# A change to a kernel

A Trainium2 kernel in raw Bass. Each change is traced through the code before it is run; then its result is given, and at the end why.

## The inputs

From the reference program:

~~~python
D_MODEL = 1024
BATCH = 1
SEQ = 512
DEPTH = 2
CHUNK = 64
N_A_LAYERS = DEPTH // 2
N_B_LAYERS = DEPTH - N_A_LAYERS
SSM_EXPAND = 2
D_INNER = SSM_EXPAND * D_MODEL
SSM_HEAD_DIM = 64
SSM_HEADS = D_INNER // SSM_HEAD_DIM
SSM_GROUPS = 8
SSM_HEADS_PER_GROUP = SSM_HEADS // SSM_GROUPS
D_STATE = 128
D_CONV = 4
CONV_DIM = D_INNER + 2 * SSM_GROUPS * D_STATE
D_IN_PROJ = 2 * D_INNER + 2 * SSM_GROUPS * D_STATE + SSM_HEADS
DT_MIN = 1e-3
DT_MAX = 1e-1
SB_HEADS = 16
SB_HEAD_DIM = D_MODEL // SB_HEADS
SB_WIDTH = SB_HEADS * SB_HEAD_DIM
Q_BLOCK = 128
D_FF = 4 * D_MODEL
DEEPNORM_ALPHA = (2 * DEPTH) ** 0.25
DEEPNORM_BETA = (8 * DEPTH) ** -0.25
LN_EPS = 1e-5
RMS_EPS = 1e-5
DEPTH_2 = 1
HEAD_DIM = 64
RWKV_HEADS = 8
RWKV_WIDTH = RWKV_HEADS * HEAD_DIM
ATT_HEADS = 8
ATT_WIDTH = ATT_HEADS * HEAD_DIM
IDX_HEADS = 8
IDX_DIM = 64
DECAY_RANK = 64
AAA_RANK = 64
GATE_RANK = 128
MAX_TOPK = 256
ROPE_THETA = 10000.0
D_FF_2 = ((8 * D_MODEL // 3 + 255) // 256) * 256
def setup_inputs(seed=0):
    out = dict(first_inputs(seed))
    for name, value in second_inputs(seed + 1).items():
        if name != "x":
            out[name + "_2"] = value
    return out
def setup_inputs(seed=0):
    import zlib
    import numpy as np
    out = dict(_drawn_inputs(seed))
    spreads = {}
    factors = {'ssm_conv_b': 2.854, 'k_k_2': 46.237, 'k_a_2': 2.833, 'lnx_g_2': 3.516, 'lnx_b_2': 24.234}
    for name, (base, spread) in spreads.items():
        noise = np.random.default_rng([zlib.crc32(name.encode()), seed]).standard_normal(out[name].shape)
        drawn = base * np.exp(spread * noise) if base else spread * noise
        out[name] = __import__('jax').numpy.asarray(drawn.astype(out[name].dtype))
    for name, factor in factors.items():
        out[name] = (out[name] * factor).astype(out[name].dtype)
    return out
~~~

## The kernel

This version passes the check below. Parts that the changes do not touch are left out, as marked.

~~~python
import itertools
import math
from contextlib import ExitStack
from dataclasses import dataclass
import numpy as np
import concourse.bass as bass
from concourse import mybir
F32 = mybir.dt.float32
F32R = mybir.dt.float32r
ALU = mybir.AluOpType
ACT = mybir.ActivationFunctionType
AX_X = mybir.AxisListType.X
P = 128
SEQ = 512
NT = SEQ // P
# ... lines 16 to 32 left out
SSM_GROUPS = 8
HPG = SSM_HEADS // SSM_GROUPS
# ... lines 35 to 47 left out
NHEAD = 8
# ... lines 49 to 63 left out
class Gemm:
    def __init__(self, kit, w, k_tiles, c0, cols, feature, k_from=0, banks=BANKS, apart=1, shift=0,
                 by_tile=False):
        self.kit, self.feature, self.banks, self.apart = kit, feature, banks, apart
# ... lines 68 to 86 left out
    def tensor(self, pe, x, after=None, norm=None):
        kit = self.kit
        i, tile = self.chunk0, self.tile0
        for j, (n, blocks) in enumerate(self.parts):
            tiles = -(-n // P) if self.feature else NT
            if j == 0 and norm is not None:
# ... lines 93 to 95 left out
                if after is not None:
                    after(j)
                continue
            for _ in self.part(pe, x, i, tile, n, blocks):
# ... lines 100 to 102 left out
            if after is not None:
                after(j)
    def part(self, pe, x, i, tile, n, blocks):
        kit = self.kit
# ... lines 107 to 109 left out
        for b, m in order:
# ... lines 111 to 118 left out
            for k in range(nk):
                xk = x(k0 + k)
                pairs = ((w.high, xk.high), (w.low, xk.high), (w.high, xk.low))
                for q, (wp, xp) in enumerate(pairs):
                    first = b == 0 and k == 0 and q == 0
                    last = b == len(blocks) - 1 and k == nk - 1 and q == 2
                    if self.feature:
                        mm = pe.matmul(out, wp[:, k, m * P:m * P + rows], xp, start=first, stop=last)
                    else:
                        mm = pe.matmul(out, xp[:, m * P:(m + 1) * P], wp[:, k, 0:n], start=first, stop=last)
            if b == len(blocks) - 1:
                mm.then_inc(kit.tile_ready, 1)
            elif m == tiles - 1:
# ... lines 132 to 139 left out
    def token_halves(self, pe, x, norm):
        kit = self.kit
        n, blocks = self.parts[0]
        last = len(blocks) - 1
        order = [(b, t) for b in range(len(blocks)) for t in range(2)]
        order += [(0, 2), (1, 2), (0, 3), (1, 3)] + [(b, t) for b in range(2, len(blocks)) for t in (2, 3)]
        for b, t in order:
# ... lines 147 to 157 left out
            for k in range(nk):
                xk = x(k0 + k)
                for q, (wp, xp) in enumerate(((w.high, xk.high), (w.low, xk.high), (w.high, xk.low))):
                    mm = pe.matmul(out, xp[:, t * P:(t + 1) * P], wp[:, k, 0:n], start=b == 0 and k == 0 and q == 0,
                                   stop=b == last and k == nk - 1 and q == 2)
            if b == last:
                mm.then_inc(kit.tile_ready, 1)
            elif t == NT - 1:
                mm.then_inc(kit.part_used, 1)
            if t == 1 and b in (0, last):
                norm.turn(pe, 2 if b == 0 else 3)
        for n, blocks in self.parts[1:]:
            for _ in self.part(pe, x, self.chunk0 + len(blocks), self.tile0 + NT, n, blocks):
                pass
    def halves(self, pe, x, n, blocks, norm):
        kit = self.kit
        half = SEQ // 2
        for s in range(2):
            norm.wait_read(pe, 2 * s + 1)
            cols = slice(s * half, (s + 1) * half)
            for b, (k0, nk) in enumerate(blocks):
# ... lines 179 to 182 left out
                for m in range(n // P):
# ... lines 184 to 187 left out
                    for k in range(nk):
                        xk = x(k0 + k)
                        for q, (wp, xp) in enumerate(((w.high, xk.high), (w.low, xk.high), (w.high, xk.low))):
                            first = b == 0 and k == 0 and q == 0
                            last = b == len(blocks) - 1 and k == nk - 1 and q == 2
                            mm = pe.matmul(out, wp[:, k, m * P:(m + 1) * P], xp[:, cols], start=first, stop=last,
# ... lines 194 to 196 left out
                    elif s == 1 and m == n // P - 1:
# ... lines 198 to 208 left out
class Project:
    def __init__(self, kit, w, k_tiles, k_from=0, by_column=None, tail=TAIL, after=None):
        self.kit, self.by_column, self.after = kit, by_column, after
# ... lines 212 to 234 left out
    def products(self, pe, x, i, k0, nk, t, n, first, last):
        kit = self.kit
        w = kit.split_ring[i % SPLIT]
        out = kit.psum[:, self.bank(2 * t + n), :]
        for k in range(nk):
            xk = x(k0 + k)
            for q, (wp, xp) in enumerate(((w.high, xk.high), (w.low, xk.high), (w.high, xk.low))):
                mm = pe.matmul(out, xp[:, t * P:(t + 1) * P], wp[:, k, :], start=first and k == 0 and q == 0,
                               stop=last and k == nk - 1 and q == 2)
        return mm
    def start_tile(self, pe, t, n):
        tile = self.tile0 + 2 * t + n
        if self.after is not None:
            for i in range(self.after.count):
                if self.after.bank(i) == self.bank(2 * t + n):
                    self.after.wait_free(pe, i)
        elif tile - self.phase0 >= BANKS:
            pe.wait_ge(self.kit.tile_free, tile - BANKS + 1)
    def tensor(self, pe, x, before=None, norm=None):
        kit = self.kit
        i = self.chunk0
        core = self.by_column
        for n in range(2 if core is not None else 0):
            for b, (k0, nk) in enumerate(self.head):
# ... lines 259 to 272 left out
        for b, (k0, nk) in enumerate(self.head if core is None else []):
            for n in range(2):
# ... lines 275 to 277 left out
                for t in range(NT) if self.after is None else (2, 3, 0, 1):
# ... lines 279 to 283 left out
        for t in range(NT):
            for n in range(2):
                for b, (k0, nk) in enumerate(self.tail):
# ... lines 287 to 293 left out
                    last = b == len(self.tail) - 1
                    mm = self.products(pe, x, c, k0, nk, t, n, b == 0 and not self.head, last)
                    if last:
                        mm.then_inc(kit.tile_ready, 1)
                    elif t == NT - 1:
# ... lines 299 to 319 left out
class Kit:
# ... lines 321 to 323 left out
        self.psum = self.tensor_psum("psum", [P, BANKS, WIDE])
# ... lines 325 to 344 left out
    def split_chunks(self, pool, upto):
        for i in range(self.split_done, min(upto, len(self.chunks))):
            _, _, nk, _, n = self.chunks[i]
# ... lines 348 to 365 left out
def over(ap, n):
    return ap.unsqueeze(len(ap.shape)).broadcast_to(list(ap.shape) + [n])
# ... lines 368 to 377 left out
class Norm:
    def __init__(self, kit, m, gemm, alpha, mode, eps, gain=None, final=None):
        self.kit, self.m, self.gemm, self.alpha, self.mode, self.gain = kit, m, gemm, alpha, mode, gain
# ... lines 381 to 419 left out
    def stats(self, dve, step, t):
# ... lines 421 to 431 left out
        if self.mode in ("rms", "last"):
# ... lines 433 to 436 left out
    def inverse(self, dve, step, t, root):
        m = self.m
        dve.wait_ge(self.s_std, self.root0 + self.roots * t + root + 1)
        r, w, ms = m.rstd[:, t:t + 1], m.std[:, t:t + 1], m.ms[:, t:t + 1]
        step(dve.reciprocal(r, w))
        step(dve.tensor_scalar(w, r, r, ms, ALU.mult, ALU.mult))
        step(dve.tensor_scalar(w, w, -0.5, 1.5, ALU.mult, ALU.add))
        step(dve.tensor_scalar(r, r, w, None, ALU.mult))
        return r
    def vector(self, dve):
        m = self.m
        step = self.kit.vector_chain(dve)
        for t in range(NT):
# ... lines 450 to 453 left out
            if self.mode in ("ln", "ln+rms"):
                step(dve.scalar_tensor_tensor(out=ht, in0=ht, scalar=m.mv[:, t, 0:1], in1=m.rows[:, 0, :],
                                              op0=ALU.subtract, op1=ALU.mult))
                r = self.inverse(dve, step, t, 0)
                ins = dve.scalar_tensor_tensor(out=ht, in0=ht, scalar=r, in1=m.rows[:, 1, :], op0=ALU.mult, op1=ALU.add)
                if self.both:
# ... lines 460 to 466 left out
                    self.inverse(dve, step, t, 1)
                    dve.engine_nop().then_inc(self.s_sq, 1)
            elif self.mode == "rms":
                r = self.inverse(dve, step, t, 0)
                ins = dve.tensor_scalar(m.unit[:, t, :], ht, r, None, ALU.mult)
            else:
                r = self.inverse(dve, step, t, 0)
# ... lines 474 to 481 left out
    def scalar(self, act):
        m = self.m
        def root(t):
# ... lines 485 to 487 left out
            if self.both:
# ... lines 489 to 492 left out
                act.activation(junk, m.h[:, t, :].rearrange("p (n c) -> p n c", n=2), ACT.Square,
# ... lines 494 to 524 left out
def project_norm(nc, kit, m, w, k_tiles, x, alpha, tag, gain=None, mode="ln", eps="ln", late=False, merged=False):
    g = Project(kit, w, k_tiles, by_column=m.core if late else None, tail=2 if merged else TAIL,
                after=m.merge_last if merged else None)
# ... lines 528 to 530 left out
    def vector(dve):
        if late:
# ... lines 533 to 540 left out
    kit.norm = norm
# ... lines 542 to 558 left out
def mlp(nc, kit, m, w1, w2, tag, mode="ln", eps="ln", gain=None):
# ... lines 560 to 562 left out
    before = kit.norm
# ... lines 564 to 575 left out
    def scalar(act):
        norm.rows(act, *m.ln_rows[tag])
        for n in range(2 * HALF):
# ... lines 579 to 587 left out
            act.activation(m.hid.high[:, n % HALF, :], m.relu_tmp[:, n % 2, :], ACT.Square).then_inc(s_high, 1)
# ... lines 589 to 605 left out
    kit.norm = norm
    return tensor, vector, scalar, gpsimd
def load_parameters(m, a, sp):
    at = 0
    for name, n in ROWS:
        sp.dma_start(m.par_rows[at:at + n, 0, :], a[name].rearrange("(r c) -> r c", c=P)).then_inc(m.parameter_rows_landed, 16)
        at += n
    sp.dma_start(m.par_rows[:, 1, :], a["conv_w"].rearrange("j (r c) -> (j r) c", c=P)).then_inc(m.parameter_rows_landed, 16)
    for n, ap in enumerate((a["dt_bias"], a["a_log"], a["ssm_d"])):
# ... lines 615 to 626 left out
class Inlet:
    gemm: object
    first: int
# ... lines 630 to 634 left out
def mamba_in(nc, kit, m, a):
# ... lines 636 to 640 left out
    kit.phase_tile0 = kit.tiles
# ... lines 642 to 658 left out
    PARAMETERS, TURNED_DT, SUMS = 2 * NT + 1, 2 * NT + 2, 2 * NT + 3
    LANDED = 16 * (len(ROWS) + 4)
    nrow = sum(n for _, n in ROWS)
# ... lines 662 to 692 left out
    def tensor(pe):
        first, small, wide = (g.stream(pe, m.x_tile) for g in (g0, gd, g1))
        def go_on(stream, n):
            for _ in range(n):
                next(stream)
        def turn_x(n):
            t, feats, _ = x_block(n)
# ... lines 700 to 741 left out
        go_on(first, 8)
        turn_parameters()
        go_on(first, 8)
        go_on(small, ROUNDS // NT)
        for j in range(len(g1.parts)):
            at = [11, 12, 14, 15] if j == 0 else [4, 7, 10, 13]
            for r in range(ROUNDS):
# ... lines 749 to 752 left out
                if r in at and 4 * j + at.index(r) < TURNED:
                    turn(4 * j + at.index(r))
# ... lines 755 to 811 left out
    def scalar(act):
# ... lines 813 to 817 left out
        def time_steps():
# ... lines 819 to 827 left out
            cs, end = kit.psum[:, 7, 0:P], kit.psum[:, 7, P:2 * P]
            act.activation(m.cs_cols[:, :, :].rearrange("p a b -> p (a b)"), cs, ACT.Copy)
            act.activation(m.ecs[:, :, :].rearrange("p a b -> p (a b)"), cs, ACT.Exp)
            act.activation(m.eend[:, :, :].rearrange("p a b -> p (a b)"), end, ACT.Exp).then_inc(s_exp, 1)
# ... lines 832 to 834 left out
        for n in range(2 * NT):
            _, feats, cols = x_block(n)
# ... lines 837 to 850 left out
    def gpsimd(pool):
        base = Chain(pool, s_base)
        fills = [(m.ident, 0.0), (m.ones, 1.0), (m.upper, 1.0), (m.upper_strict, 1.0),
                 (m.halves, 0.0), (m.eps_mem[:, 0:1], LN_EPS),
                 (m.eps_mem[:, 1:2], NORM_EPS), (m.eps_mem[:, 2:3], LNX_EPS), (m.eps_mem[:, 3:4], RMS_EPS),
                 (m.eps_mem[:, 4:5], 1.0), (m.neg_ones, -1.0), (m.neg_lower, -1.0)]
        for ap, v in fills:
            base.mark(pool.memset(ap, v))
        base.wait()
        cut = Chain(pool, s_sel)
        cut.mark(pool.affine_select(out=m.ident[:, :], in_=m.ident[:, :], compare_op=ALU.not_equal, fill=1.0, base=0,
                                    pattern=[[-1, P]], channel_multiplier=1))
        cut.wait()
        kit.split_chunks(pool, 6)
        more_constants(kit, m, pool)
        kit.split_chunks(pool, g1.last_chunk + SPLIT)
    return tensor, vector, scalar, gpsimd
class StateSpaceCore:
    PART = 2 * NT
    STEPS = NT * SSM_GROUPS
    GW = HPG * 64
    SUMS, DECAYS, OUTPUTS, TURNS = 1, 3, 5, 7
    AHEAD, LONGER = 6, (1, 3, 4, 8, 12, 15, 19, 22, 26, 29)
    CONVOLVED = {1: 1, 3: 2, 4: 3}
    LAST_SILU = 6
    def __init__(self, nc, kit, m, a):
        self.kit, self.m, self.a = kit, m, a
        self.inlet = m.inlet
        self.g = Gemm(kit, a["w_in"], KD, 0, D_INNER, False, banks=NT, apart=2, shift=2)
        self.pieces = [2 + (i in self.LONGER) for i in range(self.STEPS)]
        assert self.AHEAD + sum(self.pieces) == 5 * 4 * NT
        self.over = []
        for j in range(SSM_GROUPS // 2):
            at = [i for i in range(self.STEPS) if self.AHEAD + sum(self.pieces[:i + 1]) >= 4 * NT * (j + 2)]
            self.over.append(at[0])
        self.s_dec = kit.sem("decay_exponents_ready")
        self.s_fall = kit.sem("decay_fall_ready")
        self.s_e = kit.sem("decay_matrix_ready")
        self.s_cb = kit.sem("cb_ready")
        self.s_mix = kit.sem("mix_matrix_ready")
        self.s_xw = kit.sem("weighted_x_ready")
        self.s_skip = kit.sem("skip_term_ready")
        self.s_y = kit.sem("chunk_products_ready")
        self.s_new = kit.sem("chunk_state_added")
        self.s_fold = kit.sem("chunk_output_added")
        self.s_gated = kit.sem("gated_ready")
        self.s_ss = kit.sem("squares_summed")
        self.s_rms = kit.sem("group_inverse_step")
        self.s_norm = kit.sem("y_normed")
        self.s_tr = kit.sem("y_transposed")
        self.s_yh = kit.sem("y_high_ready")
        self.s_yl = kit.sem("y_low_ready")
    def split(self, i):
        j, p = i // self.PART, i % self.PART
        return p // 2, 2 * j + p % 2
    def states(self, i):
        return sum(1 for n in range(i) if self.split(n)[0] < NT - 1)
    def x(self, c, g):
        return self.m.y[:, c, g * self.GW:(g + 1) * self.GW]
    def by_head(self, ap):
        return ap.rearrange("p (h d) -> p h d", d=64)
    def heads(self, g):
        return slice(g * HPG, (g + 1) * HPG)
    def gate(self, t):
        return self.m.gate_tmp[t]
    def turn(self, pe, k):
        kit, m = self.kit, self.m
        pe.wait_ge(self.s_norm, 2 * NT * (k // NT + 1))
        if k >= 1:
            pe.wait_ge(self.s_yl, k)
        for c in range(NT):
            mm = pe.transpose(kit.psum[:, self.TURNS, c * P:(c + 1) * P], m.y[:, c, k * P:(k + 1) * P], m.ident[:, :])
        mm.then_inc(self.s_tr, 1)
    def start(self, pe, t, n):
        if n == 0:
            self.g.wait_free(pe, self.g.count - NT + t)
        elif t == 0:
            pe.wait_ge(self.s_e, self.STEPS)
            pe.wait_ge(self.s_fold, self.STEPS)
        elif t == 1:
# ... lines 931 to 944 stand in the diff
    def tensor(self, pe):
        kit, m = self.kit, self.m
        last = self.inlet
        pieces = itertools.chain(last.gemm.stream(pe, m.x_tile), self.g.stream(pe, m.x_tile))
        done = 0
        def go_on(n):
            nonlocal done
            for _ in range(n):
                if done % NT == 0 and done < 4 * NT:
                    last.start(pe, done // NT)
                next(pieces)
                done += 1
        def decays(i):
            c, g = self.split(i)
            if i == 0:
                pe.wait_ge(kit.tile_free, last.gemm.tile0)
            if i >= 1:
                pe.wait_ge(self.s_e, i)
            bank = kit.psum[:, self.DECAYS, :]
            sums = m.sums_by_head[c // 2][:, c % 2].rearrange("p r l -> p (r l)")
            pe.matmul(bank, m.group_r[:, g:g + 1].broadcast_to([P, P]), sums,
                      start=True, stop=True).then_inc(self.s_dec, 1)
        def products(i):
            c, g = self.split(i)
            blk = slice(c * P, (c + 1) * P)
            if c == 0:
                pe.wait_ge(last.s_silu, X_TILES + SSM_GROUPS + g + 1)
            if i >= 1:
                pe.wait_ge(self.s_mix, i)
                pe.wait_ge(self.s_new, self.states(i))
            pe.matmul(kit.psum[:, self.SUMS, 0:P], m.bcF[:, g, blk], m.bcF[:, SSM_GROUPS + g, blk],
                      start=True, stop=True).then_inc(self.s_cb, 1)
        def outputs(i):
            c, g = self.split(i)
            blk = slice(c * P, (c + 1) * P)
            if i >= 1:
                pe.wait_ge(self.s_fold, i)
            yb = kit.psum[:, self.OUTPUTS, :]
            if c > 0:
                pe.matmul(yb[:, self.GW:2 * self.GW], m.bcF[:, SSM_GROUPS + g, blk], m.state[:, g % 2, :],
                          start=True, stop=True)
            pe.wait_ge(self.s_xw, i + 1)
            pe.wait_ge(self.s_mix, i + 1)
            if c < NT - 1:
                pe.matmul(kit.psum[:, self.SUMS, P:P + self.GW], m.bTok[:, c, g * P:(g + 1) * P], m.xw[:, i % 2, :],
                          start=True, stop=True)
            for r in range(HPG):
                mm = pe.matmul(yb[:, r * 64:(r + 1) * 64], m.decay[:, r, :], m.xdt[:, i % 2, r * 64:(r + 1) * 64],
                               start=True, stop=True)
            mm.then_inc(self.s_y, 1)
        go_on(self.AHEAD)
        decays(0)
        for i in range(self.STEPS):
            go_on(1)
            products(i)
            for k in self.turns(i):
                self.turn(pe, k)
            go_on(self.pieces[i] - 1)
            if i + 1 < self.STEPS:
                decays(i + 1)
            outputs(i)
    def scalar(self, act):
        kit, m = self.kit, self.m
        def exp(i):
            c, g = self.split(i)
            act.wait_ge(self.s_dec, i + 1)
            for r in range(HPG):
                h = g * HPG + r
                fall = kit.psum[:, self.DECAYS, r * P:(r + 1) * P]
                ins = act.activation(fall, fall, ACT.Relu, bias=m.cs_cols[:, c, h:h + 1], scale=-1.0)
            ins.then_inc(self.s_fall, 1)
            act.wait_ge(self.s_fall, i + 1)
            if i >= 1:
                act.wait_ge(self.s_y, i)
            act.activation(m.decay[:, :, :].rearrange("p r l -> p (r l)"), kit.psum[:, self.DECAYS, :], ACT.Exp, scale=-1.0)\
               .then_inc(self.s_e, 1)
        def silu(n):
            ps = self.g.wait_tile(act, n)
            if n >= NT:
                act.wait_ge(self.s_gated, n - NT + 1)
# ... lines 1025 to 1037 stand in the diff
            act.wait_ge(self.s_ss, 2 * NT * (j + 1))
            act.activation(r, m.gss[:, :, 2 * j:2 * j + 2], ACT.Ln, bias=m.eps["rms"], scale=1.0 / self.GW).then_inc(self.s_rms, 1)
            act.wait_ge(self.s_rms, 2 * j + 1)
            act.activation(r, r, ACT.Exp, scale=-0.5).then_inc(self.s_rms, 1)
        def normalise(j):
            act.wait_ge(self.s_rms, 2 * j + 2)
            for t in range(NT):
                for g in (2 * j, 2 * j + 1):
                    act.activation(self.x(t, g), self.x(t, g), ACT.Copy, scale=m.gstd[:, t, g:g + 1]).then_inc(self.s_norm, 1)
        def high(k):
            act.wait_ge(self.s_tr, k + 1)
            act.activation(m.y_tile(k).high, kit.psum[:, self.TURNS, :], ACT.Copy, scale=m.col("norm_w", k))\
               .then_inc(self.s_yh, 1)
        for i in range(self.STEPS + 9):
            if i < self.STEPS:
                exp(i)
# ... lines 1054 to 1069 stand in the diff
            if i in self.over:
                for t in range(NT):
                    silu(NT * self.over.index(i) + t)
    def gpsimd(self, pool):
        kit, m = self.kit, self.m
        def weigh(i):
            c, g = self.split(i)
            x = self.by_head(self.x(c, g))
            if i >= 2:
                pool.wait_ge(self.s_y, i - 1)
            ins = pool.tensor_tensor(self.by_head(m.xdt[:, i % 2, :]), x, over(m.dt[:, c, self.heads(g)], 64), ALU.mult)
            if c < NT - 1:
                ins = pool.tensor_tensor(self.by_head(m.xw[:, i % 2, :]), x, over(m.wend[:, c, self.heads(g)], 64), ALU.mult)
            ins.then_inc(self.s_xw, 1)
        def skip(i):
            c, g = self.split(i)
            pool.wait_ge(self.s_xw, i + 1)
            y = self.by_head(self.x(c, g))
            pool.tensor_tensor(y, y, over(m.head_rows[:, 2, self.heads(g)], 64), ALU.mult).then_inc(self.s_skip, 1)
        pool.wait_ge(self.inlet.s_tf, X_TILES)
        pool.wait_ge(kit.tile_free, self.inlet.gemm.tile0 - NT)
        for i in range(self.STEPS):
            weigh(i)
            skip(i)
            if i >= NT:
                kit.split_chunks(pool, self.g.chunk0 + 3 + (4 * (i - NT) + 2) // 7)
        kit.split_chunks(pool, self.g.last_chunk + SPLIT)
    def vector(self, dve):
        kit, m = self.kit, self.m
        st = kit.vector_chain(dve)
        def mix(i):
            dve.wait_ge(self.s_cb, i + 1)
            st(dve.tensor_tensor(m.past_cb, kit.psum[:, self.SUMS, 0:P], m.upper, ALU.mult))
            dve.wait_ge(self.s_e, i + 1)
            dve.tensor_tensor(m.decay[:, :, :], m.decay[:, :, :], across(m.past_cb, HPG), ALU.mult).then_inc(self.s_mix, 1)
        def fold(i):
            c, g = self.split(i)
            y, s = self.x(c, g), m.state[:, g % 2, :]
            yb, new = kit.psum[:, self.OUTPUTS, :], kit.psum[:, self.SUMS, P:P + self.GW]
            dve.wait_ge(self.s_y, i + 1)
            if c == 0:
                dve.tensor_copy(s, new).then_inc(self.s_new, 1)
            elif c < NT - 1:
                dve.wait_ge(self.s_new, self.states(i - 1))
                st(dve.tensor_tensor(self.by_head(s), self.by_head(s), over(m.eend[:, c, self.heads(g)], 64), ALU.mult))
                dve.tensor_tensor(s, s, new, ALU.add).then_inc(self.s_new, 1)
            dve.wait_ge(self.s_skip, i + 1)
            if c == 0:
                dve.tensor_tensor(y, y, yb[:, 0:self.GW], ALU.add).then_inc(self.s_fold, 1)
            else:
                st.mark(dve.tensor_tensor(y, y, yb[:, 0:self.GW], ALU.add))
                st(dve.tensor_tensor(self.by_head(m.ytmp), self.by_head(yb[:, self.GW:2 * self.GW]),
                                     over(m.ecs[:, c, self.heads(g)], 64), ALU.mult))
                dve.tensor_tensor(y, y, m.ytmp, ALU.add).then_inc(self.s_fold, 1)
        def gated(j, t):
            dve.wait_ge(kit.tile_free, self.g.tile0 + NT * j + t + 1)
            dve.wait_ge(self.s_fold, self.PART * j + 2 * t + 2)
            y = m.y[:, t, j * WIDE:(j + 1) * WIDE]
            dve.tensor_tensor(y, y, self.gate(t), ALU.mult).then_inc(self.s_gated, 1)
        def low(k):
            dve.wait_ge(self.s_yh, k + 1)
            dve.scalar_tensor_tensor(out=m.y_tile(k).low, in0=kit.psum[:, self.TURNS, :], scalar=m.col("norm_w", k),
                                     in1=m.y_tile(k).high.bitcast(F32), op0=ALU.mult, op1=ALU.subtract)\
               .then_inc(self.s_yl, 1)
        self.inlet.conv(dve, self.inlet.first)
        for i in range(self.STEPS + 9):
            if 1 <= i <= self.STEPS:
                fold(i - 1)
            if i < self.STEPS:
# ... lines 1139 to 1148 stand in the diff
    m.core = StateSpaceCore(nc, kit, m, a)
    return m.core.tensor, m.core.vector, m.core.scalar, m.core.gpsimd
def sb_project(nc, kit, m, a):
    gq = Gemm(kit, a["sb_w_q"], KD, 0, D, True)
    gk = Gemm(kit, a["sb_w_k"], KD, 0, D, True)
    gv = Gemm(kit, a["sb_w_v"], KD, 0, D, False)
    before = kit.norm
    def tensor(pe):
        gq.tensor(pe, m.x_tile, norm=before)
        gk.tensor(pe, m.x_tile)
        gv.tensor(pe, m.x_tile)
    def scalar(act):
        for g, dst in ((gq, m.qF), (gk, m.kF)):
            for n in range(g.count):
                ps = g.wait_tile(act, n)
                act.activation(dst[:, n, :], ps, ACT.Copy, scale=HD ** -0.5 if g is gq else 1.0)\
                   .then_inc(kit.tile_free, 1)
        for n in range(gv.count):
            ps = gv.wait_tile(act, n)
            act.activation(m.vTok[:, n % NT, (n // NT) * WIDE:(n // NT + 1) * WIDE], ps, ACT.Copy)\
               .then_inc(kit.tile_free, 1)
    def gpsimd(pool):
        kit.split_chunks(pool, gv.last_chunk + SPLIT)
    return tensor, None, scalar, gpsimd
def sb_attend(nc, kit, m, a):
    s_z = kit.sem("sb_logits_ready")
    s_sw = [kit.sem(f"sb_other_half_landed{n}") for n in range(2)]
    s_soft = kit.sem("sb_last_abs_then_exp_then_ln_ready")
    s_lo = kit.sem("sb_softplus_ready")
    s_t = kit.sem("sb_later_blocks_summed")
    s_x = kit.sem("sb_exponent_ready")
    s_w = kit.sem("sb_weights_raw")
    s_cut = kit.sem("sb_weights_ready")
    s_o = kit.sem("sb_out_ready")
    s_oh = kit.sem("sb_out_high_ready")
    s_of = kit.sem("sb_out_read")
    START = [0, 512, 896, 1152]
    BANK = [(0, 0), (1, 0), (2, 0), (2, 256)]
    SPANS = [(2, 896, 384, (2, 3)), (1, 512, 384, (1,)), (0, 0, 512, (0,))]
    NS = len(SPANS)
    def bank(h, b, q=None):
        n, c = BANK[b]
        c += (0 if q is None else q - b * P)
        return kit.psum[:, 3 * (h % 2) + n, c:BANK[b][1] + SEQ - b * P]
    def packed(buf, h, b, q=None):
        c = START[b] + (0 if q is None else q - b * P)
        return buf[:, h % 2, c:START[b] + SEQ - b * P]
    def own_queries(buf, h, n):
        _, c, w, blocks = SPANS[n]
        if len(blocks) == 1:
            return buf[:, h % 2, c:c + P].unsqueeze(1)
        return buf[:, h % 2, c:c + 3 * P].rearrange("p (b q) -> p b q", q=P)[:, 0:3:2, :]
    def later(h, b, q=None):
        c = {1: 0, 0: 2 * P}[b]
        return m.later[:, h % 2, c + (0 if q is None else q - (b + 1) * P):c + SEQ - (b + 1) * P]
    def rows(h):
        return slice((h % 2) * 64, (h % 2) * 64 + 64)
    def other_q(h, b):
        return m.swap[rows(h + 1), (h // 2) % 2, 0, (b - 1) * P:]
    def other_k(h, b):
        return m.swap[rows(h + 1), (h // 2) % 2, 1, (b - 1) * P:b * P]
    def weights(h, b):
        c = START[b]
        return m.wt[:, h % 3, c:c + SEQ - b * P]
    def tensor(pe):
        def logits(h):
            for n, (_, _, _, blocks) in enumerate(SPANS):
                if h >= 2:
                    pe.wait_ge(s_w, NS * (h - 2) + n + 1)
                    if n == 0:
                        pe.wait_ge(s_sw[(h // 2) % 2], 32 * ((h // 2 + 1) // 2))
                for b in blocks:
                    if h >= 2 and b >= 1:
                        k, q = other_k(h, b), other_q(h, b)
                    else:
                        k, q = m.kF[rows(h), h // 2, b * P:(b + 1) * P], m.qF[rows(h), h // 2, b * P:]
                    mm = pe.matmul(bank(h, b), k, q, start=(b != 3), stop=True, skip_group_check=True)
                mm.then_inc(s_z, 1)
        def exponents(h):
            for n, (_, _, _, blocks) in enumerate(SPANS):
                pe.wait_ge(s_lo, NS * h + n + 1)
                for b in blocks:
# ... lines 1231 to 1235 left out
                    elif b < 2:
# ... lines 1237 to 1257 left out
    def scalar(act):
# ... lines 1259 to 1264 left out
        def ln(h):
            for n, (bk, c, w, _) in enumerate(SPANS):
# ... lines 1267 to 1279 left out
        for h in range(SB_HEADS + 2):
# ... lines 1281 to 1288 left out
            if h < SB_HEADS:
                if h >= 3:
                    act.wait_ge(s_o, (h - 3) // 2 + 1)
                for n, (bk, c, w, _) in enumerate(SPANS):
# ... lines 1293 to 1295 left out
    def vector(dve):
        step = kit.vector_chain(dve)
        def softplus(h):
            dve.wait_ge(s_soft, 3 * h + 3)
            for n, (bk, c, w, _) in enumerate(SPANS):
# ... lines 1301 to 1343 left out
def head_sums(kit, m, pe, bank, t, squares):
    for c in range(NT):
        n = 2 * (NT * t + c)
        mm = pe.matmul(kit.psum[:, bank, n:n + 2], squares[:, t, c * P:(c + 1) * P],
# ... lines 1348 to 1356 left out
def second_front(nc, kit, m, a):
# ... lines 1358 to 1365 left out
    before = kit.norm
    WIDE_ROWS = [12, 13, 4, 5, 6, 7, 0, 1, 2, 3, 8, 9, 10, 11]
    STEPS = NT * NHEAD
    PAIRS = STEPS // 2
# ... lines 1370 to 1409 left out
    def score(t):
        at = t * (t + 1) // 2 * P
        return m.score[:, at:at + (t + 1) * P]
    def bias(t):
        at = t * (t + 1) // 2 * P
        return m.bias_r[:, at:at + (t + 1) * P]
# ... lines 1416 to 1423 left out
    def tensor(pe):
        qkv = ga.stream(pe, m.x_tile)
        wide = itertools.chain(*(g.stream(pe, m.x_tile) for g in (gl, gk, gr, gv)))
        def go_on(stream, n):
            for _ in range(n):
# ... lines 1429 to 1460 left out
        def turn_qk(t):
            if t == 0:
                pe.wait_ge(s_relu, STEPS)
# ... lines 1464 to 1505 left out
        for _ in gj.stream(pe, m.x_tile):
# ... lines 1507 to 1556 left out
    def scalar(act):
# ... lines 1558 to 1599 left out
        def copy(i):
# ... lines 1601 to 1604 left out
            else:
                act.wait_ge(s_acc, STEPS)
            act.activation(m.probT[:, i % 2, 0:n], kit.psum[:, 6, 0:n], ACT.Copy).then_inc(s_tc, 1)
        def normalise(p):
            n = pair(p)[2]
            act.wait_ge(s_inv, p + 1)
            for s in range(2):
                x = m.prob[:, (2 * p + s) % 4, 0:n]
                act.activation(x, x, ACT.Copy, scale=m.prec[:, s, :]).then_inc(s_sc, 1)
# ... lines 1614 to 1643 left out
        for p in range(PAIRS + 2):
# ... lines 1645 to 1651 left out
            if p < PAIRS:
                normalise(p)
# ... lines 1654 to 1681 left out
    def gpsimd(pool):
        for t in range(NT):
            kit.split_chunks(pool, ga.chunk0 + 10 + t)
            pool.wait_ge(s_acc, (t + 1) * NHEAD)
            last = score(t)[:, t * P:]
            pool.affine_select(out=last, in_=last, compare_op=ALU.is_ge, fill=FUTURE,
# ... lines 1688 to 1690 left out
    def vector(dve):
# ... lines 1692 to 1714 left out
        def choose(t, rounds=ROUNDS, first=True, last=True):
            sc, wk = score(t), m.work[:, 0:(t + 1) * P]
            if first:
# ... lines 1718 to 1720 left out
            else:
                if first:
                    step(dve.tensor_scalar(wk, sc, IDX_SCALE, None, ALU.mult))
                for _ in range(rounds):
                    step(dve.max(m.best[:, :], wk))
                    step(dve.match_replace(wk, m.best[:, :], wk, REMOVED))
                if not last:
# ... lines 1728 to 1742 left out
        def inverse(p):
            dve.wait_ge(s_p, 2 * p + 2)
            rows = slice((2 * p) % 4, (2 * p) % 4 + 2)
            dve.reciprocal(m.prec[:, :, 0], m.psum_row[:, rows, 0]).then_inc(s_inv, 1)
# ... lines 1747 to 1755 left out
        for i in range(STEPS):
# ... lines 1757 to 1759 left out
            elif i >= 2 * NHEAD:
                choose(1, 1, i == 2 * NHEAD, i == STEPS - 1)
# ... lines 1762 to 1766 left out
        choose(2, CHOICE[0], last=False)
        shift(0)
        shift(1)
        for p in range(PAIRS + 2):
# ... lines 1771 to 1775 left out
            elif p < 12:
# ... lines 1777 to 1779 left out
            if p < PAIRS:
                inverse(p)
# ... lines 1782 to 1826 left out
def rwkv_scan(nc, kit, m, a):
# ... lines 1828 to 1858 left out
    def level_part(c, at):
        a0 = level_banks(c)[0]
        return kit.psum[:, a0:a0 + 2, at:at + 256].rearrange("p g (q c) -> p g q c", q=NHP)
    def cell(c, at, u, h):
        a0, col = level_banks(c)[0] + u // NHP, at + (u % NHP) * 64
# ... lines 1864 to 1874 left out
    def groups(ap):
        return ap.rearrange("p (g q) c -> p g q c", g=2)
# ... lines 1877 to 1896 left out
    def tensor(pe):
        def turn(c):
# ... lines 1899 to 1904 left out
            for n, src in enumerate((m.kkF, m.aF, m.rwF, m.rwF)):
# ... lines 1906 to 1926 left out
        def pairs(c, n):
            if n == 0:
                pe.wait_ge(s_tr, 4 * c + 3)
            elif n == 1:
# ... lines 1931 to 1955 left out
        def level_x(c, lv):
# ... lines 1957 to 1959 left out
            for u, h in ORDER:
                if lv < LAST or h == 0:
                    at = rows(side(u, h))
                    mm = pe.matmul(cell(c, 256, u, h), m.Yc[s][at, u, :], m.U[s][at, u, :], start=True, stop=True)
# ... lines 1964 to 2008 left out
        def new_state(c):
# ... lines 2010 to 2013 left out
            for q in range(NHP):
                for left, right, last in ((m.betC[d], m.SA, False), (m.gamC[d], m.vC[d], True)):
                    for g in range(2):
                        hd = head(2 * q + g)
                        mm = pe.matmul(kit.psum[rows(g), 6, q * 64:(q + 1) * 64], left[:, hd], right[:, hd],
                                       start=not last, stop=last, skip_group_check=True)
# ... lines 2020 to 2087 left out
    def scalar(act):
        def copies(c):
# ... lines 2090 to 2092 left out
            for n, dst in enumerate((m.kapC, m.betC, m.gamC, m.vC)):
                act.wait_ge(s_tt, 4 * c + n + 1)
                act.activation(dst[d][:, :], kit.psum[:, 4 + n, :], ACT.Copy).then_inc(s_tr, 1)
        def far(c):
            act.wait_ge(s_ne, 2 * c + 2)
            for g in range(2):
                ins = act.activation(groups(m.farL[c % 2][rows(1)])[:, g], far_half(g), ACT.Copy)
            ins.then_inc(s_fc, 1)
        def level_u(c, lv):
            s = c % 2
            act.wait_ge(s_u[s], product(c, lv))
            act.activation(groups(m.U[s]), level_part(c, 0), ACT.Copy).then_inc(s_uc[s], 1)
        def level_y(c, lv):
            s = c % 2
            act.wait_ge(s_yt[s], version(c, lv))
            act.activation(groups(m.Yc[s]), level_part(c, 256), ACT.Copy).then_inc(s_yu[s], 1)
# ... lines 2109 to 2193 left out
    def vector(dve):
        step = kit.vector_chain(dve)
        def near(c):
# ... lines 2197 to 2200 left out
            dve.tensor_copy(groups(m.kb[s]), near_half(c, 0)).then_inc(s_kb, 1)
        def near_x(c):
            s = c % 2
            x = groups(m.Xc[s])
# ... lines 2205 to 2217 left out
        def level_x(c, lv):
            s = c % 2
            dve.wait_ge(s_dx[s], product(c, lv))
            if lv < LAST:
                x = groups(m.Xc[s])
# ... lines 2223 to 2228 left out
        def new_state(c):
# ... lines 2230 to 2238 left out
            step(dve.tensor_tensor(s, s, over(m.emid[:, c, :], 64), ALU.mult))
            dve.tensor_tensor(s, s, over(m.emid[:, c + 1, :], 64), ALU.mult).then_inc(s_st, 1)
# ... lines 2241 to 2263 left out
def finish_merge(nc, kit, m, a):
# ... lines 2265 to 2292 left out
    SUMS, BONUS, SQUARES, GATE, SPREAD = (NHP * n for n in range(5))
    def bank(n):
        return kit.psum[:, 5 + n % 3, :]
    def tensor(pe):
        gates = itertools.chain(*(g.stream(pe, m.x_tile) for g in plan[0][:2]))
        def go_on(n):
            for _ in range(n):
# ... lines 2300 to 2339 left out
        for j, (ga, gb, ya, yb) in enumerate(plan):
# ... lines 2341 to 2349 left out
    def scalar(act):
        def gate(j, n):
            g, dst = (plan[j][0], m.gate_a) if n < 4 else (plan[j][1], m.gate_b)
            ps = g.wait_tile(act, n % 4)
            if j >= 1:
                act.wait_ge(s_used, 4 * (j - 1) + n % 4 + 1)
            act.activation(dst[:, n % 4, :], ps, ACT.Sigmoid).then_inc(kit.tile_free, 1)
        act.dma_start(m.g_up[:, :], a["g_up"]).then_inc(s_up, 16)
        for t in range(NHP):
            act.wait_ge(s_cen, t + 1)
            act.activation(m.ysqF[:, t, :], m.yaF[:, t, :], ACT.Square).then_inc(s_sq, 1)
# ... lines 2361 to 2363 left out
        for t in range(NHP):
            act.wait_ge(s_fp, GATE + t + 1)
            act.activation(m.outgateF[:, t, :], bank(8 + t), ACT.Copy).then_inc(s_gr, 1)
            gate(0, t)
# ... lines 2368 to 2375 left out
        for n in range(4, 8):
            gate(0, n)
        for j in range(PARTS):
            if j >= 1:
                for n in range(8):
                    gate(j, n)
# ... lines 2382 to 2384 left out
    def vector(dve):
# ... lines 2386 to 2420 left out
        for j, (ga, gb, ya, yb) in enumerate(plan):
            gb.wait_free(dve, 3)
            for g, gate in ((ya, m.gate_a), (yb, m.gate_b)):
                for n in range(4):
                    ps = g.wait_tile(dve, n)
                    dve.tensor_tensor(gate[:, n, :], gate[:, n, :], ps, ALU.mult).then_inc(kit.tile_free, 1)
# ... lines 2427 to 2436 left out
def ffn(nc, kit, m, a, final):
# ... lines 2438 to 2447 left out
    before = kit.norm
    norm = Norm(kit, m, down[1], 1.0, "last", "norm", final=final)
# ... lines 2450 to 2454 left out
    def tensor(pe):
        for q, sub in enumerate(plan):
            for c, (gg, gu) in enumerate(sub):
# ... lines 2458 to 2460 left out
    def scalar(act):
        norm.rows(act, m.normf)
        n = 0
        for q, sub in enumerate(plan):
# ... lines 2465 to 2479 left out
    def vector(dve):
        n = 0
        for q, sub in enumerate(plan):
# ... lines 2483 to 2504 left out
class Memory:
    def __init__(self, kit):
# ... lines 2507 to 2521 left out
        early = kit.nc.alloc_sbuf_tensor_at("decay_sums_by_head", [P, 2, HPG, P], F32R, offset=masks_at)
# ... lines 2523 to 2528 left out
        self.eps = {k: self.eps_mem[:, n:n + 1] for n, k in enumerate(("ln", "norm", "lnx", "rms"))}
# ... lines 2530 to 2543 left out
        self.col0, at = {}, 0
        for name, n in ROWS:
            self.col0[name] = at
            at += n
        self.rest_mu = self.par_cols[:, 0, at:at + RW_COLS // P]
# ... lines 2549 to 2553 left out
        self.dt_raw, self.dt_abs, self.dt, _, self.cs_cols, self.ecs, self.eend, self.wend = \
# ... lines 2555 to 2560 left out
        self.sums_by_head = [early[:, :, :, :], self.hid.low[:, 6:8, :].rearrange("p a b -> p (a b)")
# ... lines 2562 to 2576 left out
        for j in range(SSM_GROUPS // 2 - 1):
            done = [SEQ * n for n in (2 * j, 2 * j + 1, SSM_GROUPS + 2 * j, SSM_GROUPS + 2 * j + 1)]
            for at in (done[0:2], done[2:4], spare, (piece(j, 0), piece(j, 1))):
                self.y_slots.append(Split(*(whole[:, o:o + SEQ] for o in at)))
# ... lines 2581 to 2607 left out
        self.eF = [[self.part(mem, at, SEQ) for mem, at in homes] for homes in (
            ((b, 17920), (b, 18432), (b, 18944)), ((r, 512), (r, 1024), (r, 1536)),
            ((b, 15360), (b, 15872), (b, 16384)), ((b, 16896), (r, 0), (b, 6144)))]
        self.cs = [self.part(mem, at, SEQ) for mem, at in ((s, 0), (s, 512), (b, 19456), (b, 19968))]
# ... lines 2612 to 2643 left out
    def part(self, mem, at, *dims):
        ap = mem[:, at:at + int(np.prod(dims))]
# ... lines 2646 to 2651 left out
def build(nc, a, out):
    with ExitStack() as ctx:
        kit = Kit(nc, ctx)
# ... lines 2655 to 2663 left out
        plan = [
            ("mamba_in", lambda: mamba_in(nc, kit, m, a)),
            ("mamba_core", lambda: mamba_core(nc, kit, m, a)),
            ("mix1", lambda: project_norm(nc, kit, m, a["w_out"], X_TILES, m.y_tile, ALPHA, "mix1", late=True)),
# ... lines 2668 to 2678 left out
            ("last", lambda: ffn(nc, kit, m, a, out)),
# ... lines 2680 to 2700 left out
        def _(sp):
# ... lines 2702 to 2722 left out
        def _(pe):
            run(pe, 0)
        @block.vector
        def _(dve):
            run(dve, 1)
        @block.scalar
        def _(act):
            run(act, 2)
        @block.gpsimd
        def _(pool):
# ... lines 2733 to 2765 left out
~~~

## The check

Each version is built for the chip and then run in the instruction-level simulator with its race detector on. The run must end, and the outputs must be finite and agree with the reference within bounds. A version can fail by a data race, a semaphore race, a deadlock, NaN or inf, wrong values, a read of memory that it has not written, or a refusal by the build. The simulator fills memory that was never written with NaN and refuses most reads of bytes that still belong to an earlier tile. The race detector takes semaphore waits and drains, with what follows from them, as order. Queue order serves between TensorE's matmuls and transposes, except in the row-tile case below; on another engine it does not order a compute instruction's write after an earlier compute instruction's read, whatever the distance. It also counts as data races, when nothing orders them, two engines on one PSUM bank and 32-partition quadrant, reads included; two matmuls from different row tiles of one tiling mode into one bank and quadrant; and two Pool instructions in which different Q7 cores both read or both write the same 16 partitions, the cores being counted from each operand's start partition. A wait on an engine's compute instruction covers its earlier compute instructions. Most reads of SBUF or PSUM bytes last written under another tensor's name are refused, padding included.

## Change 1, to the kernel above

~~~diff
--- before.py
+++ after.py
@@ -931,14 +931,21 @@
             pe.wait_ge(self.s_yl, X_TILES)
     def before(self, pe, k):
         pe.wait_ge(self.s_yl, k)
-    def due(self, i, after):
-        return [(j, i - at - after) for j, at in enumerate(self.over) if i - at >= after]
+    def groups(self, i, after, end):
+        *early, last = range(len(self.over))
+        return [j for j in early if i == self.over[j] + after] + [last] * (i == self.STEPS + end)
+    def gating(self, i):
+        *early, last = range(len(self.over))
+        now = [(j, i - self.over[j] - 1) for j in early if 0 <= i - self.over[j] - 1 < NT]
+        return now + [(last, t) for t in range(NT) if i == self.STEPS]
     def turns(self, i):
-        return [NT * j + q for j, q in self.due(i, 5) if q < NT]
+        *early, last = range(len(self.over))
+        first = {j: self.over[j] + NT + 3 for j in early} | {last: self.STEPS + 3}
+        return [NT * j + i - at for j, at in first.items() if 0 <= i - at < NT]
     def between(self, pe, n, b, t):
         left = [k for i in range(self.STEPS, self.STEPS + 2 * NT) for k in self.turns(i)]
         at = 2 * b + t // 2 if n == 0 and t % 2 == 1 else None
-        late = [0] + list(range(5, 9))
+        late = [0, 1, 2] + list(range(6, 10))
         assert len(left) == len(late)
         if at in late:
             self.turn(pe, left[late.index(at)])
@@ -1025,13 +1032,11 @@
             act.activation(self.gate(n % NT), ps, ACT.Silu).then_inc(kit.tile_free, 1)
         def squares(j, t):
             act.wait_ge(self.s_gated, NT * j + t + 1)
-            if t == 0 and j >= 1:
-                act.wait_ge(self.s_yl, NT * j)
             for q in range(2):
                 n = 2 * (NT * j + t) + q
                 if n >= 2:
                     act.wait_ge(self.s_ss, n - 1)
-                act.activation(kit.psum[:, self.TURNS, q * self.GW:(q + 1) * self.GW], self.x(t, 2 * j + q), ACT.Square,
+                act.activation(self.gate(t)[:, q * self.GW:(q + 1) * self.GW], self.x(t, 2 * j + q), ACT.Square,
                                accum_out=m.gss[:, t, 2 * j + q:2 * j + q + 1]).then_inc(self.s_ss, 1)
         def inverse(j):
             r = m.gstd[:, :, 2 * j:2 * j + 2]
@@ -1054,16 +1059,14 @@
             if i == self.STEPS:
                 act.wait_ge(self.s_y, self.STEPS)
                 act.dma_start(m.h, self.a["x"].rearrange("b (t p) d -> (b p) t d", p=P)).then_inc(m.h_landed, 16)
+            for j, t in self.gating(i):
+                squares(j, t)
+            for j in self.groups(i, NT + 1, 1):
+                inverse(j)
+            for j in self.groups(i, NT + 2, 1):
+                normalise(j)
             for k in self.turns(i):
                 high(k)
-            for j, n in self.due(i, 1):
-                if n < 2:
-                    squares(j, 2 * n)
-                    squares(j, 2 * n + 1)
-                elif n == 2:
-                    inverse(j)
-                elif n == 3:
-                    normalise(j)
             if i == self.LAST_SILU:
                 for n in range(NT):
                     self.inlet.silu(act, self.inlet.first + n)
@@ -1139,10 +1142,8 @@
                 mix(i)
             if i in self.CONVOLVED:
                 self.inlet.conv(dve, self.inlet.first + self.CONVOLVED[i])
-            for j, n in self.due(i, 1):
-                if n < 2:
-                    gated(j, 2 * n)
-                    gated(j, 2 * n + 1)
+            for j, t in self.gating(i):
+                gated(j, t)
             for k in self.turns(i):
                 low(k)
 def mamba_core(nc, kit, m, a):
~~~

### Trace

1. Hunks in order.
 - `due` is replaced by `groups(i, after, end)` and `gating(i)`; `turns(i)` gets a new schedule. These are Python indices only.
 - `between`: `late` becomes `[0, 1, 2] + [6..9]`, which sets where PE issues transposes into bank 7 (`TURNS`) during the next phase.
 - `squares`: the wait on `s_yl` at t == 0 goes. The junk output moves from PSUM bank 7 to `self.gate(t)`, columns q*256 to q*256+255.
 - `scalar`: squares, inverse and normalise now come before `high`, on the new schedule.
 - `vector`: `gated` runs one t per step.

2. Schedule numbers. NT = 4, STEPS = 32. `pieces` is 2, or 3 for i in LONGER. AHEAD plus the running sum is 32 at i=10, 48 at 17, 64 at 24, 80 at 31, so `over` = [10, 17, 24, 31].
 - `gating`: j=0 at i=11..14, j=1 at 18..21, j=2 at 25..28, j=3 all four t at i=32.
 - `inverse` (after 5): i=15, 22, 29, and 33 for j=3. `normalise` (after 6): 16, 23, 30, and 33.
 - `turns`: k 0..3 at 17..20, 4..7 at 24..27, 8..11 at 31..34, 12..15 at 35..38. Both engine loops run to i=40, so every k is reached once.

3. Does the `between` assert hold? For i in 32..39 `left` = 9, 10, 11, 12, 13, 14, 15, seven entries; `late` is 0, 1, 2, 6, 7, 8, 9, seven entries. PE emits turn(8) at its own step 31, and 0..7 earlier. The order is increasing, as `s_tr` needs.

4. Is `at` = 9 ever reached? It needs b=4, t=3. The old list reached 8 (b=4, t=1) and the odd values 5 and 7 (t=3), so both the block and that t are visited. The call itself is in left-out lines.

5. Can PE need a y tile before it turns it? `w_in` has 8 k tiles per part in 4 blocks (16 rounds over 4 token tiles), so two k tiles per 512-wide block. If `w_out` is cut alike, block b reads tiles 2b and 2b+1: block 4 needs 8 and 9, with turn(9) at block 0; block 5 needs 10 and 11, turned at blocks 0 and 1; block 6 needs 12 and 13, turned in block 3; block 7 needs 14 and 15, turned in block 4. All precede. The `w_out` cut is not printed; three tiles per block would make block 4 want tile 14 too soon, but the shared ring's two-tile chunks point the other way.

6. Deadlock at first trips, i=11. ACT: exp(11), then squares(0,0) waits `s_gated` >= 1. DVE: fold(10), mix(11), gated(0,0). mix(11) needs `s_e` 12, from exp(11), already ahead of squares, and `s_cb` 12 from PE products(11). PE's `go_on(1)` before it needs a bank freed by silu(0), issued at ACT i=10. gated(0,0) needs that silu and `s_fold` >= 2. No cycle.

7. Middle trip, i=17 and 18. PE turn(0) at 17 waits `s_norm` >= 8, from normalise(0) at ACT i=16, whose exp(16) needs decays(16), issued in PE step 15, and `s_y` 16 from outputs(15). high(0) precedes silu(4..7) on ACT; PE step 18 wants silu(4), whose predecessor high(0) wants only turn(0) of step 17. At 18, DVE does gated(1,0) and then low(1); ACT does squares(1,0) and then high(1). Same order on both, and turn(1) waits `s_yl` >= 1 from low(0) at 17. Closed.

8. Last trips. PE step 31: products(31), turn(8) (needs `s_norm` 24 from ACT i=30 and `s_yl` 8 from i=27), remaining pieces, outputs(31). DVE mix(31) comes before low(8), so outputs(31) gets `s_mix` 32. ACT i=31: high(8), then silu(12..15), needing `s_gated` 9..12, done at DVE 25..28. At i=32 DVE runs fold(31) before gated(3,0..3), whose largest demand is `s_fold` 24+6+2 = 32. ACT squares(3,t) follows it. high(9) sits after those squares; its transpose, at block 0 of the next phase, waits only for `s_norm` 24 and `s_yl` 9. turn(11) wants low(10) at i=33, behind inverse(3) and normalise(3), which depend on no PE work after outputs(31) except turn(9), for which high(9) ahead of them on ACT waits. turn(12) wants `s_norm` 32, from i=33. No cycle.

9. Does squares writing `gate(t)` race with gated's read on DVE? `act.wait_ge(self.s_gated, NT * j + t + 1)` stands before the write, and the increment is on that very read. The earlier silu write is ordered too, since gated waited on its `tile_free`.

10. Does the next silu into the same buffer race with the squares write? silu(4..7) at ACT i=17 waits `s_gated`, which predates squares. ACT has however passed inverse(0) at i=15, whose `act.wait_ge(self.s_ss, 2 * NT * (j + 1))` = 8 covers every square of j=0. Likewise 22 before 24 and 29 before 31. Ordered by a wait, not just the queue. gated(1,t) then waits for silu's `tile_free`, so it reads silu data, not squares.

11. Operand legality: `gate(t)` is the SBUF operand of a [128, 512] tensor_tensor, so a 256-column slice is in bounds and ACT may write it. `accum_out` is unchanged.

12. What did the removed `s_yl` wait guard? ACT writing bank 7 while DVE low or PE transposes used it. Bank 7 now has PE transposes, high and low: turn(k) waits `s_yl` k, high waits `s_tr`, low waits `s_yh`. The Trainium skill's PSUM page says two engines on one bank and quadrant collide even for reads; this chain keeps them apart. For turn(0), with no `s_yl` wait, `s_norm` 8 covers ACT's earlier use, and through `s_gated` DVE's earlier instructions. Project's use of bank 7 still has `pe.wait_ge(self.s_yl, X_TILES)`.

13. Is `y` safe without that wait? squares(j) reads columns written by gated(j) under `s_gated`; normalise rewrites them in place after `s_ss` and both `s_rms` steps; transposes wait `s_norm`. Groups use disjoint columns, so overlap of turns(j) with gating(j+1) touches different bytes.

14. Could `gate_tmp` be shared with something written while squares(3) still write? The `m.h` DMA is issued before them at i=32, but the old gated(3) reads were also unordered with it, so sharing would already race. `y_tile(12..15)` writes follow inverse(3)'s `s_ss` wait even if they lived there. Other homes of that memory are in left-out lines.

15. y slots on retired `bcF` blocks are now written at 17, 24 and 31 or after, when products and outputs of those groups (up to i=7, 15, 23) are finished and ordered through `s_fold`. Later is no worse.

16. Weighing: no fault follows from the printed lines. The riskiest access is squares' junk write into `gate(t)`, closed against DVE by `s_gated` and against the next silu by the `s_ss` wait in `inverse`. Left-out block sizes and aliases of `gate_tmp` are the remaining doubt. The forecast is that the version passes.

Verdict before the run: it passes the check (chance of passing: 87 in 100).

### Result

The version passed the check. It also gave the right result on a Trainium2 chip.

## Why change 1 passed

A near version deadlocked:

~~~text
DeadlockException: Deadlock detected!
simulate(): machine quiescent with 15 timeline(s) still parked — deadlock:
  Core 0: ACT waits for DVE, DVE waits for ACT.
  Core 0: ACT is stuck at I-17698 (EventSemaphore, just before kernel.py:1041): y_low_ready (Sem155) is 3 and must be >= 4. DVE I-14806 (TensorScalarPtr, kernel.py:1135) would add 1, but comes 3 instructions after I-14801, where DVE is stuck; 12 more instructions would add to it.
[cut]
~~~

From that version to this one (the hunks that bear on the fault; 2 others are left out):

~~~diff
--- before.py
+++ after.py
@@ -932,19 +932,19 @@
     def before(self, pe, k):
         pe.wait_ge(self.s_yl, k)
-    def gating(self, i, last):
-        *early, end = range(len(self.over))
+    def groups(self, i, after, end):
+        *early, last = range(len(self.over))
+        return [j for j in early if i == self.over[j] + after] + [last] * (i == self.STEPS + end)
+    def gating(self, i):
+        *early, last = range(len(self.over))
         now = [(j, i - self.over[j] - 1) for j in early if 0 <= i - self.over[j] - 1 < NT]
-        return now + [(end, t) for t in range(NT) if i == last]
-    def scaling(self, i):
-        *early, end = range(len(self.over))
-        return [j for j in early if i == self.over[j] + NT + 1] + [end for _ in range(1) if i == self.STEPS + 2]
+        return now + [(last, t) for t in range(NT) if i == self.STEPS]
     def turns(self, i):
-        *early, end = range(len(self.over))
-        first = {j: self.over[j] + NT + 2 for j in early} | {end: self.STEPS + 3}
+        *early, last = range(len(self.over))
+        first = {j: self.over[j] + NT + 3 for j in early} | {last: self.STEPS + 3}
         return [NT * j + i - at for j, at in first.items() if 0 <= i - at < NT]
     def between(self, pe, n, b, t):
         left = [k for i in range(self.STEPS, self.STEPS + 2 * NT) for k in self.turns(i)]
         at = 2 * b + t // 2 if n == 0 and t % 2 == 1 else None
-        late = [0, 1] + list(range(6, 10))
+        late = [0, 1, 2] + list(range(6, 10))
         assert len(left) == len(late)
         if at in late:
@@ -1033,11 +1033,9 @@
         def squares(j, t):
             act.wait_ge(self.s_gated, NT * j + t + 1)
-            if t == 0 and j >= 1:
-                act.wait_ge(self.s_yl, NT * j)
             for q in range(2):
                 n = 2 * (NT * j + t) + q
                 if n >= 2:
                     act.wait_ge(self.s_ss, n - 1)
-                act.activation(kit.psum[:, self.TURNS, q * self.GW:(q + 1) * self.GW], self.x(t, 2 * j + q), ACT.Square,
+                act.activation(self.gate(t)[:, q * self.GW:(q + 1) * self.GW], self.x(t, 2 * j + q), ACT.Square,
                                accum_out=m.gss[:, t, 2 * j + q:2 * j + q + 1]).then_inc(self.s_ss, 1)
         def inverse(j):
~~~

The easiest break is the reuse of PSUM bank 7 (`TURNS`) while one group's transposes overlap the next group's squares. In the near version `turns` gives k = 0..3 at i = 16..19, while `gating` gives squares(1, 0) at i = 18, behind `act.wait_ge(self.s_yl, NT * j)`, that is 4. By then only low(0..2) can finish. low(3) needs high(3), which ACT issues at i = 19, after the blocked wait. The message shows this: `y_low_ready` is 3 and must be >= 4, with 12 further increments, low(4..15), behind I-14806. I-14801 on DVE likely waits for ACT work of i = 19; the message does not name that wait.

This version turns k = 0..3 even later, at 17..20, so keeping the wait would close the same cycle (not run). The wait is gone, and the junk output moves to `self.gate(t)[...]`, so squares no longer touch bank 7. There the chain `s_tr`, `s_yh`, `s_yl` keeps PE, ACT and DVE apart, as the PSUM page's bank and quadrant rule demands.

The gate buffer is kept right by two code waits. `s_gated` puts DVE's read before the junk write. inverse(0) at i = 15 waits `s_ss` >= 8 before silu(4) rewrites it at i = 17; 22 before 24 and 29 before 31 repeat this.

The trace in hindsight. The forecast was right. Steps 9, 10 and 12 decided it: junk ordered after gated's read, before the next silu, and bank 7 left to transposes, high and low. Step 7 traced the overlap at i = 17 and 18 without a cycle. Step 1 is false in "`gated` runs one t per step": for j = 3 all four run at i = 32, as step 2 says. Step 12 gave what the removed wait guarded, but not that keeping it would deadlock at i = 18. Step 5 guessed at the `w_out` blocks and step 14 rested on left-out homes of `gate_tmp`; the pass leaves no failure from either in the run, though the layouts remain unprinted.

To carry over. When consumer steps are moved later so that one group overlaps the next, compare every cross-group wait with the issue step of the increment it needs; if such a wait is removed, check that the access it guarded no longer touches the shared bank and that the new scratch buffer is ordered by waits or drains on both sides.
